# A change to a kernel

A Trainium2 kernel in Tile for eight cores. Each change is traced through the code before it is run; then its result is given, and at the end why.

## The inputs

From the reference program:

~~~python
D_MODEL = 1024
BATCH = 1
SEQ = 2048
DEPTH = 1
DEC_BATCH = 1
DEC_SEQ = 512
PAST_LEN = 128
N_META = 16
EPS = 1e-6
CONV_WIDTH = 3 * D_MODEL // 8
CONV_HEADS = 6
POOL_GROUPS = 4
POOL_WINDOWS = (2, 4, 8, 16)
POOL_WIDTH = 3 * D_MODEL // 8
POOL_GROUP_DIM = POOL_WIDTH // POOL_GROUPS
FOURIER_HEADS = 4
FOURIER_WIDTH = D_MODEL - CONV_WIDTH - POOL_WIDTH
FOURIER_HEAD_DIM = FOURIER_WIDTH // FOURIER_HEADS
MIX_WIDTH = CONV_WIDTH + POOL_WIDTH + FOURIER_WIDTH
IN_WIDTH = 3 * CONV_WIDTH + POOL_WIDTH + FOURIER_WIDTH
D_FF = -(-8 * D_MODEL // (3 * 256)) * 256
kernel_name = "hymba_conv_pool_fourier_encoder"
_drawn_inputs = setup_float32
def setup_float32(seed: int = 0) -> dict:
    key = jax.random.key(0)
    ks = jax.random.split(key, 16)
    f32 = jnp.float32
    nrm = lambda k, shape, s: jax.random.normal(k, shape, f32) * s
    return {
        "x_prompt": nrm(ks[0], (BATCH, SEQ, D_MODEL), 1.0),
        "x_sample": nrm(ks[1], (DEC_BATCH, DEC_SEQ, D_MODEL), 1.0),
        "meta_tokens": nrm(ks[2], (N_META, D_MODEL), 1.0),
        "norm1_g": 1.0 + nrm(ks[3], (DEPTH, D_MODEL), 0.02),
        "w_in": nrm(ks[4], (DEPTH, D_MODEL, IN_WIDTH), D_MODEL ** -0.5),
        "conv_w": nrm(ks[5], (DEPTH, 3, CONV_WIDTH), 3 ** -0.5),
        "pool_w": nrm(ks[6], (DEPTH, POOL_GROUPS, POOL_GROUP_DIM, POOL_GROUP_DIM), POOL_GROUP_DIM ** -0.5),
        "pool_scale": 1.0 + nrm(ks[7], (DEPTH, POOL_WIDTH), 0.1),
        "mix_g": 1.0 + nrm(ks[8], (DEPTH, MIX_WIDTH), 0.02),
        "w_out": nrm(ks[9], (DEPTH, MIX_WIDTH, D_MODEL), MIX_WIDTH ** -0.5),
        "norm2_g": 1.0 + nrm(ks[10], (DEPTH, D_MODEL), 0.02),
        "w_gate_up": nrm(ks[11], (DEPTH, D_MODEL, 2 * D_FF), D_MODEL ** -0.5),
        "w_down": nrm(ks[12], (DEPTH, D_FF, D_MODEL), D_FF ** -0.5),
        "final_g": 1.0 + nrm(ks[13], (D_MODEL,), 0.02),
    }
def setup_float32(seed=0):
    import zlib
    import numpy as np
    out = dict(_drawn_inputs(seed))
    spreads = {}
    factors = {'norm1_g': 2.941, 'mix_g': 3.879, 'norm2_g': 5.215, 'final_g': 2.739}
    for name, (base, spread) in spreads.items():
        noise = np.random.default_rng([zlib.crc32(name.encode()), seed]).standard_normal(out[name].shape)
        drawn = base * np.exp(spread * noise) if base else spread * noise
        out[name] = __import__('jax').numpy.asarray(drawn.astype(out[name].dtype))
    for name, factor in factors.items():
        out[name] = (out[name] * factor).astype(out[name].dtype)
    return out
def setup_inputs():
    return {k: jnp.asarray(v).astype(jnp.bfloat16) for k, v in setup_float32(0).items()}
~~~

## The kernel

This version passes the check below. Lines that stand in the diff are not repeated here, as marked.

~~~python
from contextlib import ExitStack
import ml_dtypes
import numpy as np
import concourse.bass as bass
from concourse import mybir
BF = mybir.dt.bfloat16
F32 = mybir.dt.float32
ACTF = mybir.ActivationFunctionType
ALU = mybir.AluOpType
D = 1024
LP, LS = 2064, 528
NP_, NS = 129, 33
NT = 2 * (NP_ + NS)
NG = NP_ + NS
EPS = 1e-6
NDFF = 2816
NF = NDFF // 128
# ... lines 18 to 24 stand in the diff
            j = i if r else i + 23
            if j < 128:
                a[i, j] = 1
        rev = np.zeros((128, 128))
        for i in range(128):
# ... lines 30 to 36 stand in the diff
            if 0 <= j <= 15:
                p2a[16 + q, 16 + j] = 1
        for q in range(48):
            i = q if r else q + 23
            if i < 48:
                p2b[32 + q, i] = 1
                if 8 <= i < 40:
                    p2c[32 + q, i - 8] = 1
            j = 47 - q if r else 54 - q
            if 0 <= j <= 47:
                p2b[80 + q, 48 + j] = 1
                if 7 <= j < 39:
                    p2c[80 + q, 32 + j - 7] = 1
        p3d = np.zeros((128, 96))
        p3a = np.zeros((128, 23))
        for i in range(31):
            p3d[i, 64 + i] = 1
        if r == 0:
            for m in range(16):
# ... lines 56 to 64 stand in the diff
    t0 = np.zeros((8, 128, NT), np.float64)
    for r in range(8):
        k = NP_ * r + 1 + np.arange(NP_)
        ks = NS * r + 1 + np.arange(NS)
        def cs(n, kk, length):
            ang = 2 * np.pi * ((n[:, None] * kk[None, :]) % length) / length
            return np.cos(ang) / np.sqrt(length), np.sin(ang) / np.sqrt(length)
        for s in range(8):
            n = NP_ * s + 1 + np.arange(128)
            c, q = cs(n, k, LP)
            tm[r, :, s, :NP_], tm[r, :, s, NP_:] = c, q
            n = NS * s + 1 + np.arange(32)
            n = np.concatenate([n, LS - n])
            c, q = cs(n, ks, LS)
            ts[r, :, s, :NS], ts[r, :, s, NS:] = c, q
        t0[r, :64, NP_:NG] = ts[r, :, 0, :NS]
        t0[r, :64, NG + NP_:] = ts[r, :, 0, NS:]
        n = np.array([NP_ * (i + 1) for i in range(15)] + [0])
        rows = 64 + np.array(list(range(15)) + [30])
        c, q = cs(n, k, LP)
        t0[r, rows, :NP_], t0[r, rows, NG:NG + NP_] = c, q
        n = np.array([NS * (i + 1) for i in range(15)] + [0])
        rows = 64 + np.array(list(range(15, 30)) + [30])
        c, q = cs(n, ks, LS)
        t0[r, rows, NP_:NG], t0[r, rows, NG + NP_:] = c, q
    b = ml_dtypes.bfloat16
    return tm.astype(b), ts.astype(b), t0.astype(b)
def _head_tables():
    a = np.arange(64)
    ang = 2 * np.pi * ((a[:, None] * a[None, :]) % 64) / 64
    out = np.zeros((128, 3, 128))
    for h in range(2):
        s = slice(64 * h, 64 * h + 64)
        out[s, 0, s] = np.cos(ang) / 8
# ... lines 99 to 123 stand in the diff
    groups = [list(range(8))]
    x, xs = ins["x_prompt"][0], ins["x_sample"][0]
    meta = ins["meta_tokens"]
# ... lines 127 to 149 stand in the diff
        psp = top.enter_context(tc.psum_pool(name="psp", bufs=8))
        def ps_tile():
            return psp.tile([128, 512], F32, name="ps")
        early = ExitStack()
# ... lines 154 to 199 stand in the diff
            sync.dma_start(out=wout[:, :, 512 * h:512 * h + 512], in_=wo_src[:, :, 512 * h:512 * h + 512])
        gu_src = w_gu.rearrange("(k p) c -> p k c", p=128)
        gut = []
        def load_gu(i):
            t = gup.tile([128, 8, 512], BF, name="gu")
            sync.dma_start(out=t[:, :, 0:256], in_=gu_src[:, :, 256 * i:256 * i + 256])
            sync.dma_start(out=t[:, :, 256:512], in_=gu_src[:, :, NDFF + 256 * i:NDFF + 256 * i + 256])
# ... lines 207 to 243 stand in the diff
        xo = per.tile([128, 8, NT], BF, name="xo")
        def outview(t, c0=0):
            return (t[:, c0:c0 + NT].rearrange("p (g c) -> p g c", g=2)[:, :, 0:NP_],
                    t[:, c0:c0 + NT].rearrange("p (g c) -> p g c", g=2)[:, :, NP_:NG])
        def inview(t):
            m = t[:, 2:288].rearrange("p (g c) -> p g c", g=2)[:, :, 6:6 + NP_]
            s = t[:, 290:384].rearrange("p (g c) -> p g c", g=2)[:, :, 6:6 + NS]
            return m, s
        for k in range(8):
# ... lines 253 to 329 stand in the diff
            return m, s
# ... lines 331 to 470 stand in the diff
            o = 128 * (f % 2)
            pg, pu = ps_tile(), ps_tile()
            for k in range(8):
# ... lines 474 to 479 stand in the diff
            act.activation(sg[:], gs[:], ACTF.Silu)
# ... lines 481 to 486 stand in the diff
            sq3 = late.tile([128, 8, 128], BF, name=f"sq3_{ci}")
            for j in range(8):
                ps = ps_tile()
                for f in range(NF):
                    pe.matmul(ps[:, 0:n], wdn[:, f, 128 * j:128 * j + 128], actT[:, f, c0:c1], start=(f == 0), stop=(f == NF - 1))
                h3f = wk.tile([128, 128], F32, name="h3f")
                for s0, s1, rev in SEGS[ci]:
                    o = h3f[:, s0:s1]
                    if rev:
                        o = o[:, ::-1]
                    dve.tensor_tensor(o, ps[:, s0:s1], h2[:, j, c0 + s0:c0 + s1], op=ALU.add)
                act.activation(sq3[:, j, :n], h3f[:, :n], ACTF.Square)
                dve.tensor_scalar(h3[:, j, :n], h3f[:, :n], gfin[:, j:j + 1], None, op0=ALU.mult)
            rp = ps_tile()
# ... lines 501 to 508 stand in the diff
                pe.matmul(tp[j // 4][0:n, 128 * (j % 4):128 * (j % 4) + 128], h3[:, j, :n], idt[:], start=True, stop=True)
            act.activation(ob[0:n, 0:512], tp[0][0:n, :], ACTF.Copy, scale=rr[0:n])
            dve.tensor_scalar(ob[0:n, 512:1024], tp[1][0:n, :], rr[0:n], None, op0=ALU.mult)
            orec = late.tile([128, 8, D], BF, name=f"orec_{ci}")
            with tc.collective(replica_groups=groups, shared_outs=[orec[0:n]], sems=1) as cc:
                (sem,) = cc.sems
                inc = cc.remote_dma_broadcast_einops(orec[0:n], ob[0:n, :], remote_sem=sem, repeat="R p f -> S p R f")
                cc.wait_inc(sem, inc, acquire=[orec[0:n]])
            emit_out(nc, outs, orec, ci)
def emit_out(nc, outs, orec, ci):
    o0, o1 = outs[0][0], outs[1][0]
    q = (nc.sync, nc.scalar)
    for r in range(8):
        e = q[r % 2]
        if ci == 0:
            lo = NP_ * r + 1 - 16
            s = max(0, -lo)
            e.dma_start(out=o0[lo + s:lo + 128, :], in_=orec[s:128, r, :])
        elif ci == 1:
            t = NP_ * r + 129 - 16
            e.dma_start(out=o0[t:t + 1, :], in_=orec[0:1, r, :])
            lo = NS * r + 1 - 16
            s = max(0, -lo)
            e.dma_start(out=o1[lo + s:lo + NS, :], in_=orec[1 + s:1 + NS, r, :])
            hi = LP - NP_ * r - 1 - 16
            e.dma_start(out=o0[hi - 93:hi + 1, :], in_=orec[34:128, r, :][:, :])
        else:
            hi = LP - NP_ * r - 95 - 16
            m = 35 if r < 7 else 34
            e.dma_start(out=o0[hi - m + 1:hi + 1, :], in_=orec[35 - m:35, r, :])
            hi = LS - NS * r - 1 - 16
            m = 33 if r < 7 else 32
            e.dma_start(out=o1[hi - m + 1:hi + 1, :], in_=orec[35 + 33 - m:68, r, :])
~~~

## The check

Each version is built for the chip and then run in the instruction-level simulator with its race detector on. The run must end, and the outputs must be finite and agree with the reference within bounds. A version can fail by a data race, a semaphore race, a deadlock, NaN or inf, wrong values, a read of memory that it has not written, or a refusal by the build. The simulator fills memory that was never written with NaN and refuses most reads of bytes that still belong to an earlier tile. Tile gives a tile its slot at its first write; tiles of one tag take their slots in the order in which the code first writes them, while other ready work may be reordered; a deadlock over slots is found when the kernel is built.

## Change 1, to the kernel above

~~~diff
--- before.py
+++ after.py
@@ -18,7 +18,7 @@
 def input_shard_spec():
     return {}
 def _perm_tables():
-    out = np.zeros((8, 128, 567), np.float32)
+    out = np.zeros((8, 128, 727), np.float32)
     for r in range(8):
         a = np.zeros((128, 128))
         for i in range(128):
@@ -30,7 +30,7 @@
             rev[i, 127 - i] = 1
         p2a = np.zeros((128, 32))
         p2b = np.zeros((128, 96))
-        p2c = np.zeros((128, 64))
+        p2c = np.zeros((128, 96))
         for q in range(16):
             p2a[q, q] = 1
             j = 15 - q if r else 22 - q
@@ -56,9 +56,9 @@
                 p3a[30 + m, m + 7] = 1
                 if m >= 1:
                     p3d[30 + m, m - 1] = 1
-        out[r] = np.concatenate([a, rev, p2a, p2b, p2c, p3d, p3a], axis=1)
+        out[r] = np.concatenate([a, rev, p2a, p2b, p2c, p3d, p3a, np.eye(128)], axis=1)
     return out.astype(ml_dtypes.bfloat16)
-PA, PJ, P2A, P2B, P2C, P3D, P3A = 0, 128, 256, 288, 384, 448, 544
+PA, PJ, P2A, P2B, P3D, P3A, PI = 0, 128, 256, 288, 480, 576, 599
 def _dft_tables():
     tm = np.zeros((8, 128, 8, 2 * NP_), np.float64)
     ts = np.zeros((8, 64, 8, 2 * NS), np.float64)
@@ -99,25 +99,61 @@
         out[s, 1, s] = np.sin(ang) / 8
         out[s, 2, s] = -np.sin(ang) / 8
     return out.astype(ml_dtypes.bfloat16)
-def _inv_counts():
-    out = np.zeros((8, 128, 3, NT), np.float32)
-    wins = (2, 4, 8, 16)
+BANDS = ((0, 0, NP_), (128, NP_ - 16, 16), (128, NG, NG), (256, NP_, NS), (256, NG + 97, 65))
+NB = sum(w for _, _, w in BANDS)
+def _band_tables():
+    out = np.zeros((8, 128, 4, NB), np.float64)
     for r in range(8):
-        pos = {}
-        for length, w, base in ((LP, NP_, 0), (LS, NS, NP_)):
-            n = w * r + 1 + np.arange(w)
-            pos[base] = (n, length)
-            pos[base + NG] = (length - n, length)
-        for base, (n, length) in pos.items():
-            for g, win in enumerate(wins):
-                left, right = win // 2, win - 1 - win // 2
-                cnt = np.minimum(n + right, length - 1) - np.maximum(n - left, 0) + 1
-                for f in range(96):
-                    row = 96 * g + f
-                    out[r, row % 128, row // 128, base:base + len(n)] = 1.0 / cnt
+        src = {}
+        for c in range(144):
+            src[c] = (0, NP_ * r - 7 + c)
+            src[144 + c] = (1, LP - 1 - NP_ * r - (c - 7))
+        for c in range(48):
+            src[288 + c] = (2, NS * r - 7 + c)
+            src[336 + c] = (3, LS - 1 - NS * r - (c - 7))
+        dst = {}
+        for j in range(NP_):
+            dst[j] = (0, NP_ * r + 1 + j)
+            dst[NG + j] = (1, LP - 1 - NP_ * r - j)
+        for j in range(NS):
+            dst[NP_ + j] = (2, NS * r + 1 + j)
+            dst[NG + NP_ + j] = (3, LS - 1 - NS * r - j)
+        where = {}
+        for c, s in src.items():
+            where[s] = c
+        for g, win in enumerate((2, 4, 8, 16)):
+            left, right = win // 2, win - 1 - win // 2
+            full = np.zeros((384, NT))
+            for o, (seg, n) in dst.items():
+                last = (LP if seg < 2 else LS) - 1
+                lo, hi = max(n - left, 0), min(n + right, last)
+                for m in range(lo, hi + 1):
+                    full[where[(seg, m)], o] = 1.0 / (hi - lo + 1)
+                full[where[(seg, n)], o] -= 1.0
+            c = 0
+            used = np.zeros_like(full)
+            for k0, o0, w in BANDS:
+                out[r, :, g, c:c + w] = full[k0:k0 + 128, o0:o0 + w]
+                used[k0:k0 + 128, o0:o0 + w] = 1
+                c += w
+            assert not (full * (1 - used)).any()
     return out
+def _mixer_tables():
+    tm, ts, t0 = _dft_tables()
+    tsf = np.zeros((8, 128, 8 * 2 * NS), np.float32)
+    tsf[:, :64] = ts.astype(np.float32).reshape(8, 64, -1)
+    hd = np.broadcast_to(_head_tables().astype(np.float32).reshape(1, 128, 384), (8, 128, 384))
+    parts = [tm.astype(np.float32).reshape(8, 128, -1), tsf, t0.astype(np.float32), hd,
+             _band_tables().reshape(8, 128, -1)]
+    return np.concatenate(parts, axis=2).astype(ml_dtypes.bfloat16)
+TS0 = 8 * 2 * NP_
+T00 = TS0 + 8 * 2 * NS
+HD0 = T00 + NT
+BD0 = HD0 + 384
+TABW = BD0 + 4 * NB
 SEGS = (((0, 128, False),), ((0, 34, False), (34, 128, True)), ((0, 35, True), (35, 68, True)))
 CHUNKS = ((0, 128), (128, 256), (256, NT))
+POOL_PIECES = ((0, 0, 0, 96, 0), (1, 1, 0, 32, 96), (2, 1, 32, 64, 0), (3, 2, 0, 64, 64), (4, 2, 64, 32, 0), (5, 3, 0, 96, 32))
 def kernel(tc, ins, outs):
     nc = tc.nc
     sync, gp, dve, act, pe = nc.sync, nc.gpsimd, nc.vector, nc.scalar, nc.tensor
@@ -127,23 +163,7 @@
     w_in, w_out = ins["w_in"][0], ins["w_out"][0]
     w_gu, w_dn = ins["w_gate_up"][0], ins["w_down"][0]
     c_perm = nc.inline_tensor(_perm_tables(), name="c_perm")
-    tm, ts, t0 = _dft_tables()
-    c_tm = nc.inline_tensor(tm, name="c_tm")
-    c_ts = nc.inline_tensor(ts, name="c_ts")
-    c_t0 = nc.inline_tensor(t0, name="c_t0")
-    c_head = nc.inline_tensor(_head_tables(), name="c_head")
-    c_inv = nc.inline_tensor(_inv_counts(), name="c_inv")
-    c_id = nc.inline_tensor(np.eye(128).astype(ml_dtypes.bfloat16), name="c_id")
-    pid = nc.partition_id()
-    first = pid > 0
-    def off(v, lo, hi):
-        return nc.s_assert_within(v, lo, hi, skip_runtime_bounds_check_because="the core index is 0..7, which gives exactly this range")
-    a0 = off(pid * 129 - first * 23, 0, 880)
-    a1 = off(pid * 129 + 105, 105, 1008)
-    b0 = off(1911 - pid * 129, 1008, 1911)
-    b1 = off(2032 + first * 7 - pid * 129, 1136, 2032)
-    sa = off(pid * 33 - first * 23, 0, 208)
-    sb = off(464 + first * 7 - pid * 33, 240, 464)
+    c_tab = nc.inline_tensor(_mixer_tables(), name="c_tab")
     with ExitStack() as top:
         per = top.enter_context(tc.sbuf_pool(name="per", bufs=1))
         gup = top.enter_context(tc.sbuf_pool(name="gup", bufs=5))
@@ -154,46 +174,59 @@
         ea = early.enter_context(tc.sbuf_pool(name="early", bufs=1))
         s1 = ExitStack()
         e1 = s1.enter_context(tc.sbuf_pool(name="e1", bufs=1))
-        perm = e1.tile([128, 567], BF, name="perm")
+        perm = per.tile([128, 727], BF, name="perm")
+        idt = perm[:, PI:PI + 128]
         T = [e1.tile([128, D], BF, name=f"T{i}") for i in range(4)]
-        gains = e1.tile([44, 128], BF, name="gains")
-        idt = per.tile([128, 128], BF, name="idt")
+        g1row = e1.tile([8, 128], BF, name="g1row")
+        gains = e1.tile([36, 128], BF, name="gains")
+        act.dma_start(out=g1row[:], in_=ins["norm1_g"][0].rearrange("(j p) -> j p", p=128))
+        sync.dma_start(out=T[3][0:15, :], in_=x[113:113 + 129 * 14 + 1:129, :])
+        gp.dma_start(out=T[3][30:46, :], in_=meta[:, :])
+        pid = nc.partition_id()
+        first = pid > 0
+        def off(v, lo, hi):
+            return nc.s_assert_within(v, lo, hi, skip_runtime_bounds_check_because="the core index is 0..7, which gives exactly this range")
+        a0 = off(pid * 129 - first * 23, 0, 880)
+        a1 = off(pid * 129 + 105, 105, 1008)
+        b0 = off(1911 - pid * 129, 1008, 1911)
+        b1 = off(2032 + first * 7 - pid * 129, 1136, 2032)
+        sa = off(pid * 33 - first * 23, 0, 208)
+        sb = off(464 + first * 7 - pid * 33, 240, 464)
+        act.dma_start(out=perm[:], in_=c_perm[bass.ds(pid, 1), :, :].rearrange("o p c -> (o p) c"))
         sync.dma_start(out=T[0][:], in_=x[bass.ds(a0, 128), :])
         act.dma_start(out=T[1][:], in_=x[bass.ds(b0, 128), :])
-        gp.dma_start(out=perm[:], in_=c_perm[bass.ds(pid, 1), :, :].rearrange("o p c -> (o p) c"))
         sync.dma_start(out=T[2][0:16, :], in_=x[bass.ds(a1, 16), :])
         act.dma_start(out=T[2][16:32, :], in_=x[bass.ds(b1, 16), :])
         sync.dma_start(out=T[2][32:80, :], in_=xs[bass.ds(sa, 48), :])
         act.dma_start(out=T[2][80:128, :], in_=xs[bass.ds(sb, 48), :])
-        sync.dma_start(out=T[3][0:15, :], in_=x[113:113 + 129 * 14 + 1:129, :])
-        act.dma_start(out=T[3][15:30, :], in_=xs[17:17 + 33 * 14 + 1:33, :])
-        gp.dma_start(out=T[3][30:46, :], in_=meta[:, :])
-        gp.dma_start(out=idt[:], in_=c_id[:, :])
-        for row, n, src in ((0, 8, ins["norm1_g"][0]), (8, 8, ins["mix_g"][0]), (16, 8, ins["norm2_g"][0]),
-                            (24, 8, ins["final_g"]), (32, 3, ins["pool_scale"][0])):
+        gp.dma_start(out=T[3][15:30, :], in_=xs[17:17 + 33 * 14 + 1:33, :])
+        for row, n, src in ((0, 8, ins["mix_g"][0]), (8, 8, ins["norm2_g"][0]),
+                            (16, 8, ins["final_g"]), (24, 3, ins["pool_scale"][0])):
             gp.dma_start(out=gains[row:row + n, :], in_=src.rearrange("(j p) -> j p", p=128))
-        gp.dma_start(out=gains[35:44, :], in_=ins["conv_w"][0].rearrange("t (j p) -> (t j) p", p=128))
-        win = ea.tile([128, 8, 1792], BF, name="win")
+        gp.dma_start(out=gains[27:36, :], in_=ins["conv_w"][0].rearrange("t (j p) -> (t j) p", p=128))
         win_src = w_in.rearrange("(k p) c -> p k c", p=128)
-        for lo, hi in ((1536, 1792), (1152, 1536), (0, 384), (768, 1152), (384, 768)):
-            sync.dma_start(out=win[:, :, lo:hi], in_=win_src[:, :, lo:hi])
-        tmt = ea.tile([128, 8, 2 * NP_], BF, name="tmt")
-        tst = ea.tile([64, 8, 2 * NS], BF, name="tst")
-        t0t = ea.tile([128, NT], BF, name="t0t")
-        head = ea.tile([128, 3, 128], BF, name="head")
-        inv = ea.tile([128, 3, NT], F32, name="inv")
-        gp.dma_start(out=tmt[:], in_=c_tm[bass.ds(pid, 1)].rearrange("o p s c -> (o p) s c"))
-        gp.dma_start(out=tst[:], in_=c_ts[bass.ds(pid, 1)].rearrange("o p s c -> (o p) s c"))
-        gp.dma_start(out=t0t[:], in_=c_t0[bass.ds(pid, 1)].rearrange("o p c -> (o p) c"))
-        gp.dma_start(out=head[:], in_=c_head[:, :, :])
-        gp.dma_start(out=inv[:], in_=c_inv[bass.ds(pid, 1)].rearrange("o p s c -> (o p) s c"))
-        pw = ea.tile([128, 3, 384], BF, name="pw")
-        gp.memset(pw[:], 0.0)
-        pool_w = ins["pool_w"][0]
-        for g, pieces in enumerate((((0, 0, 96, 0),), ((0, 96, 32, 0), (1, 0, 64, 32)),
-                                    ((1, 64, 64, 0), (2, 0, 32, 64)), ((2, 32, 96, 0),))):
-            for kt, p0, n, r0 in pieces:
-                gp.dma_start(out=pw[p0:p0 + n, kt, 96 * g:96 * g + 96], in_=pool_w[g, r0:r0 + n, :])
+        def load_win(name, lo, hi):
+            t = ea.tile([128, 8, hi - lo], BF, name=name)
+            sync.dma_start(out=t[:], in_=win_src[:, :, lo:hi])
+            return t
+        w_f = load_win("w_f", 1536, 1792)
+        w_xa = load_win("w_xa", 0, 384)
+        w_gc = load_win("w_gc", 768, 1152)
+        w_p = load_win("w_p", 1152, 1536)
+        ones = per.tile([128, 128], BF, name="ones")
+        dve.memset(ones[:], 1.0)
+        epst = per.tile([128, 1], F32, name="epst")
+        dve.memset(epst[:], EPS)
+        act.preload_act_table_set("natural_log_exp_and_others")
+        onef = per.tile([1, 1], F32, name="onef")
+        dve.memset(onef[:], 1.0)
+        tab = ea.tile([128, TABW], BF, name="tab")
+        gp.dma_start(out=tab[:], in_=c_tab[bass.ds(pid, 1), :, :].rearrange("o p c -> (o p) c"))
+        pw = ea.tile([96, 6, 128], BF, name="pw")
+        dve.memset(pw[:], 0.0)
+        for q, g, c, n, o in POOL_PIECES:
+            gp.dma_start(out=pw[:, q, o:o + n], in_=ins["pool_w"][0][g, :, c:c + n])
+        w_gb = load_win("w_gb", 384, 768)
         wout = ea.tile([128, 8, D], BF, name="wout")
         wo_src = w_out.rearrange("(k p) c -> p k c", p=128)
         for h in range(2):
@@ -207,37 +240,26 @@
             gut.append(t)
         for i in range(5):
             load_gu(i)
-        ones = per.tile([128, 128], BF, name="ones")
-        dve.memset(ones[:], 1.0)
-        ones3 = ea.tile([128, 384], F32, name="ones3")
-        dve.memset(ones3[:], 1.0)
-        epst = per.tile([128, 1], F32, name="epst")
-        dve.memset(epst[:], EPS)
-        gps = ps_tile()
-        pe.matmul(gps[:, 0:44], gains[0:44, :], idt[0:44, 0:44], start=True, stop=True)
-        gcol = per.tile([128, 44], F32, name="gcol")
-        dve.tensor_copy(gcol[:], gps[:, 0:44])
-        g1, gmix, g2, gfin, pscale, cw = (gcol[:, 0:8], gcol[:, 8:16], gcol[:, 16:24], gcol[:, 24:32],
-                                          gcol[:, 32:35], gcol[:, 35:44])
+        def rstd(out, mean_sq, scale):
+            n = out.shape[0]
+            act.activation(out, mean_sq, ACTF.Ln, bias=epst[0:n], scale=scale)
+            act.activation(out, out, ACTF.Exp, scale=-0.5)
         nrow = (128, 128, 128, 46)
         ms = e1.tile([128, 4], F32, name="ms")
+        dve.memset(ms[:], 0.0)
         junk = e1.tile([128, D], BF, name="junk")
-        for i in range(4):
-            act.activation(junk[:nrow[i], :], T[i][:nrow[i], :], ACTF.Square, accum_out=ms[:nrow[i], i:i + 1])
-        hl = e1.tile([128, 4, 2], BF, name="hl")
-        hlb = e1.tile([128, 4, 2, 128], BF, name="hlb")
-        for i in range(4):
-            n = nrow[i]
-            dve.tensor_copy(hl[:n, i, 0:1], ms[:n, i:i + 1])
-            dve.tensor_tensor(hl[:n, i, 1:2], ms[:n, i:i + 1], hl[:n, i, 0:1], op=ALU.subtract)
-            dve.tensor_copy(hlb[:n, i], hl[:n, i, :].unsqueeze(2).to_broadcast([n, 2, 128]))
+        for i in (3, 0, 1, 2):
+            act.activation(junk[:nrow[i], :], T[i][:nrow[i], :], ACTF.Square, scale=1.0 / 32, accum_out=ms[:nrow[i], i:i + 1])
+        g1ps = ps_tile()
+        pe.matmul(g1ps[:, 0:8], g1row[:], idt[0:8, 0:8], start=True, stop=True)
+        g1 = per.tile([128, 8], F32, name="g1")
+        dve.tensor_copy(g1[:], g1ps[:, 0:8])
         def perm_mm(out_full, lhs_of):
             pe.matmul(out_full[:, 0:128], lhs_of(0, 128), perm[:, PA:PA + 128], start=True, stop=False)
             pe.matmul(out_full[:, 160:288], lhs_of(1, 128), perm[:, PJ:PJ + 128], start=False, stop=False)
             pe.matmul(out_full[:, 128:160], lhs_of(2, 128), perm[:, P2A:P2A + 32], start=False, stop=False)
-            pe.matmul(out_full[:, 288:384], lhs_of(2, 128), perm[:, P2B:P2B + 96], start=False, stop=False)
+            pe.matmul(out_full[:, 288:480], lhs_of(2, 128), perm[:, P2B:P2B + 192], start=False, stop=False)
             pe.matmul(out_full[:, 384:480], lhs_of(3, 46), perm[0:46, P3D:P3D + 96], start=False, stop=False)
-            pe.matmul(out_full[:, 384:448], lhs_of(2, 128), perm[:, P2C:P2C + 64], start=False, stop=False)
             pe.matmul(out_full[:, 0:23], lhs_of(3, 46), perm[0:46, P3A:P3A + 23], start=False, stop=False)
             pe.matmul(out_full[:, 288:311], lhs_of(3, 46), perm[0:46, P3A:P3A + 23], start=False, stop=True)
         xg = ea.tile([128, 8, 480], BF, name="xg")
@@ -253,77 +275,60 @@
             tp = ps_tile()
             perm_mm(tp, lambda i, n: T[i][0:n, 128 * k:128 * k + 128])
             dve.tensor_scalar(xg[:, k, :], tp[:, 0:480], g1[:, k:k + 1], None, op0=ALU.mult)
-            om, os_ = outview(xo[:, k])
-            im, is_ = inview(tp)
-            act.copy(om, im)
-            act.copy(os_, is_)
+            for o, i in zip(outview(xo[:, k]), inview(tp)):
+                act.copy(o, i)
+        hl = e1.tile([128, 4, 2], BF, name="hl")
+        hlb = e1.tile([128, 4, 2, 128], BF, name="hlb")
+        dve.tensor_copy(hl[:, :, 0], ms[:])
+        dve.tensor_tensor(hl[:, :, 1], ms[:], hl[:, :, 0], op=ALU.subtract)
+        dve.tensor_copy(hlb[:], hl[:].unsqueeze(3).to_broadcast([128, 4, 2, 128]))
         rps = ps_tile()
-        def acc_perm(dst):
-            def mm(c0, c1, i, n, p0, start, stop):
-                pe.matmul(dst[:, c0:c1], hlb[0:n, i, 0, :], perm[0:n, p0:p0 + c1 - c0], start=start, stop=False)
-                pe.matmul(dst[:, c0:c1], hlb[0:n, i, 1, :], perm[0:n, p0:p0 + c1 - c0], start=False, stop=stop)
-            mm(0, 128, 0, 128, PA, True, False)
-            mm(160, 288, 1, 128, PJ, False, False)
-            mm(128, 160, 2, 128, P2A, False, False)
-            mm(288, 384, 2, 128, P2B, False, False)
-            mm(0, 23, 3, 46, P3A, False, False)
-            mm(288, 311, 3, 46, P3A, False, True)
-        acc_perm(rps)
-        rtok = ps_tile()
-        mfull = e1.tile([128, 4, 128], BF, name="mfull")
-        dve.memset(mfull[:], 0.0)
-        dve.tensor_copy(mfull[:, 0, 0:120], perm[:, PA + 8:PA + 128])
-        dve.tensor_copy(mfull[:, 1, 120:128], perm[:, P2A:P2A + 8])
-        dve.tensor_copy(mfull[0:46, 2, 0:15], perm[0:46, P3A + 8:P3A + 23])
-        dve.tensor_copy(mfull[:, 3, 0:9], perm[:, P2A + 16 + 7:P2A + 32])
-        m1b = e1.tile([128, 128], BF, name="m1b")
-        dve.memset(m1b[:], 0.0)
-        dve.tensor_copy(m1b[:, 9:128], perm[:, PJ:PJ + 119])
-        p2cz = e1.tile([128, 96], BF, name="p2cz")
-        dve.memset(p2cz[:], 0.0)
-        dve.tensor_copy(p2cz[:, 0:64], perm[:, P2C:P2C + 64])
-        def tok_acc(col, m, terms):
-            seq = [(lh, i, n, h) for lh, i, n in terms for h in range(2)]
-            for q, (lh, i, n, h) in enumerate(seq):
-                pe.matmul(rtok[0:m, col:col + 1], lh, hl[0:n, i, h:h + 1], start=(q == 0), stop=(q == len(seq) - 1))
-        tok_acc(0, 128, [(mfull[:, 0, :], 0, 128), (mfull[:, 1, :], 2, 128), (mfull[0:46, 2, :], 3, 46)])
-        tok_acc(1, 128, [(m1b[:], 1, 128), (mfull[:, 3, :], 2, 128)])
-        tok_acc(2, 96, [(p2cz[:], 2, 128), (perm[0:46, P3D:P3D + 96], 3, 46)])
-        rt = ea.tile([128, 4], F32, name="rt")
-        dve.memset(rt[:], 1.0)
-        act.activation(rt[:, 0:2], rtok[:, 0:2], ACTF.Sqrt, bias=epst[:], scale=1.0 / D)
-        act.activation(rt[0:96, 2:3], rtok[0:96, 2:3], ACTF.Sqrt, bias=epst[0:96], scale=1.0 / D)
-        dve.reciprocal(rt[:, 0:3], rt[:, 0:3])
-        dve.tensor_scalar(rt[:, 3:4], rt[:, 1:2], -1.0, None, op0=ALU.mult)
+        def acc(c0, w, i, n, p0, start=False, stop=False):
+            for h in range(2):
+                pe.matmul(rps[:, c0:c0 + w], hlb[0:n, i, h, :], perm[0:n, p0:p0 + w],
+                          start=start and h == 0, stop=stop and h == 1)
+        acc(0, 128, 0, 128, PA, start=True)
+        acc(160, 128, 1, 128, PJ)
+        acc(128, 32, 2, 128, P2A)
+        acc(288, 192, 2, 128, P2B)
+        acc(384, 96, 3, 46, P3D)
+        acc(0, 23, 3, 46, P3A)
+        acc(288, 23, 3, 46, P3A, stop=True)
+        R = ea.tile([128, 480], F32, name="R")
+        rstd(R[:], rps[:, 0:480], 1.0)
         xab = ps_tile()
+        for c0, o in ((8, 0), (151, 256)):
+            for k in range(8):
+                pe.matmul(xab[:, o:o + 256], xg[:, k, c0:c0 + 128], w_f[:, k, :], start=(k == 0 and o == 0), stop=(k == 7 and o == 256))
+        rtps = ps_tile()
+        TOK = ((8, 128), (151, 128), (384, 96), (0, 128), (128, 128), (256, 128))
+        for q, (c0, w) in enumerate(TOK):
+            pe.matmul(rtps[0:w, q:q + 1], R[0:1, c0:c0 + w], onef[:], start=(q == 0), stop=(q == 5))
         xd = ps_tile()
         for k in range(8):
-            pe.matmul(xab[:, 0:256], xg[:, k, 8:136], win[:, k, 1536:1792], start=(k == 0), stop=(k == 7))
-        for k in range(8):
-            pe.matmul(xab[:, 256:512], xg[:, k, 151:279], win[:, k, 1536:1792], start=(k == 0), stop=(k == 7))
-        for k in range(8):
-            pe.matmul(xd[0:96, 0:256], xg[:, k, 384:480], win[:, k, 1536:1792], start=(k == 0), stop=(k == 7))
+            pe.matmul(xd[0:96, 0:256], xg[:, k, 384:480], w_f[:, k, :], start=(k == 0), stop=(k == 7))
+        rt = ea.tile([128, 7], F32, name="rt")
+        dve.tensor_copy(rt[:, 0:2], rtps[:, 0:2])
+        dve.tensor_copy(rt[0:96, 2:3], rtps[0:96, 2:3])
+        dve.tensor_copy(rt[:, 3:6], rtps[:, 3:6])
+        dve.tensor_scalar(rt[:, 6:7], rt[:, 1:2], -1.0, None, op0=ALU.mult)
         pay = ea.tile([128, 768], BF, name="pay")
         dve.memset(pay[96:128, 512:768], 0.0)
-        xa_s = ea.tile([128, 256], F32, name="xa_s")
+        xa_s = e1.tile([128, 256], F32, name="xa_s")
         act.activation(xa_s[:], xab[:, 0:256], ACTF.Copy, scale=rt[:, 0:1])
         dve.scalar_tensor_tensor(pay[:, 0:256], xab[:, 256:512], rt[:, 1:2], xa_s[:], op0=ALU.mult, op1=ALU.add)
-        dve.scalar_tensor_tensor(pay[:, 256:512], xab[:, 256:512], rt[:, 3:4], xa_s[:], op0=ALU.mult, op1=ALU.add)
         act.activation(pay[0:96, 512:768], xd[0:96, 0:256], ACTF.Copy, scale=rt[0:96, 2:3])
+        dve.scalar_tensor_tensor(pay[:, 256:512], xab[:, 256:512], rt[:, 6:7], xa_s[:], op0=ALU.mult, op1=ALU.add)
         rec = ea.tile([128, 8, 768], BF, name="rec")
         with tc.collective(replica_groups=groups, shared_outs=[rec[:]], sems=1) as cc:
             (sem,) = cc.sems
             inc = cc.remote_dma_broadcast_einops(rec[:], pay[:], remote_sem=sem, repeat="R p f -> S p R f")
             cc.wait_inc(sem, inc, acquire=[rec[:]])
-        R = ea.tile([128, 384], F32, name="R")
-        act.activation(R[:], rps[:, 0:384], ACTF.Sqrt, bias=epst[:], scale=1.0 / D)
-        dve.reciprocal(R[:], R[:])
-        Ro = ea.tile([128, NT], F32, name="Ro")
-        rm, rs = inview(R)
-        om, os_ = outview(Ro)
-        gp.tensor_copy(om, rm)
-        gp.tensor_copy(os_, rs)
-        Rc2 = ea.tile([128, 332], F32, name="Rc2")
+        gps = ps_tile()
+        pe.matmul(gps[:, 0:36], gains[:], idt[0:36, 0:36], start=True, stop=True)
+        gcol = per.tile([128, 36], F32, name="gcol")
+        act.copy(gcol[:], gps[:, 0:36])
+        gmix, g2, gfin, pscale, cw = gcol[:, 0:8], gcol[:, 8:16], gcol[:, 16:24], gcol[:, 24:27], gcol[:, 27:36]
         def cin(t):
             m = t[:, 2:288].rearrange("p (g c) -> p g c", g=2)[:, :, 5:136]
             s = t[:, 290:384].rearrange("p (g c) -> p g c", g=2)[:, :, 5:40]
@@ -331,140 +336,168 @@
         def cpk(t):
             v = t[:, 0:332].rearrange("p (g c) -> p g c", g=2)
             return v[:, :, 0:131], v[:, :, 131:166]
+        Ro = ea.tile([128, NT], F32, name="Ro")
+        for o, i in zip(outview(Ro), inview(R)):
+            gp.tensor_copy(o, i)
+        Rc2 = ea.tile([128, 332], F32, name="Rc2")
         for o, i in zip(cpk(Rc2), cin(R)):
-            gp.tensor_tensor(o, i, i, op=ALU.mult)
+            dve.tensor_tensor(o, i, i, op=ALU.mult)
         s1.close()
         e2 = early.enter_context(tc.sbuf_pool(name="e2", bufs=2, reuse_waits="tile"))
-        dd = ea.tile([128, 3, NT], BF, name="dd")
-        pieces = {0: ((0, 96, 2), (96, 128, 4)), 1: ((0, 64, 4), (64, 128, 8)), 2: ((0, 32, 8), (32, 64, 16), (64, 128, 16))}
-        for t in range(3):
-            ps = ps_tile()
-            for k in range(8):
-                c0 = 1152 + 128 * t
-                pe.matmul(ps[:, 0:384], win[:, k, c0:c0 + 128], xg[:, k, 0:384], start=(k == 0), stop=(k == 7))
-            v = e2.tile([128, 384], F32, name="v")
-            cs = e2.tile([128, 385], F32, name="cs")
-            dsum = e2.tile([128, NT], F32, name="dsum")
-            dve.memset(cs[:, 0:1], 0.0)
-            dve.tensor_tensor(v[:], ps[:, 0:384], R[:], op=ALU.mult)
-            dve.tensor_tensor_scan(cs[:, 1:385], ones3[:], v[:], 0.0, op0=ALU.mult, op1=ALU.add)
-            for p0, p1, w in pieces[t]:
-                left = w // 2
-                for base, step, n, oc in ((0, 144, NP_, 0), (288, 48, NS, NP_)):
-                    hi0, lo0 = base + 8 + left, base + 8 - left
-                    for g in range(2):
-                        gp.tensor_tensor(dsum[p0:p1, NG * g + oc:NG * g + oc + n],
-                                         cs[p0:p1, hi0 + step * g:hi0 + step * g + n],
-                                         cs[p0:p1, lo0 + step * g:lo0 + step * g + n], op=ALU.subtract)
-            gp.tensor_tensor(dsum[:], dsum[:], inv[:, t], op=ALU.mult)
-            for o, a, b in zip(outview(dd[:, t]), outview(dsum[:]), inview(v[:])):
-                gp.tensor_tensor(o, a, b, op=ALU.subtract)
         mixin = ea.tile([128, 8, NT], F32, name="mixin")
-        def conv_mm(ps, c0):
+        def conv_mm(ps, w, t):
             (om, os_) = cpk(ps)
             for k in range(8):
                 im, is_ = cin(xg[:, k])
-                pe.matmul(om, win[:, k, c0:c0 + 128], im, start=(k == 0), stop=False)
-                pe.matmul(os_, win[:, k, c0:c0 + 128], is_, start=False, stop=(k == 7))
+                wk_ = w[:, k, 128 * t:128 * t + 128]
+                pe.matmul(om, wk_, im, start=(k == 0), stop=False)
+                pe.matmul(os_, wk_, is_, start=False, stop=(k == 7))
         ys = []
-        for t in range(3):
+        def conv_tile(t):
             pxa = ps_tile()
-            conv_mm(pxa, 128 * t)
-            xas = e2.tile([128, 332], F32, name="xas")
-            dve.tensor_tensor(xas[:], pxa[:, 0:332], Rc2[:], op=ALU.mult)
+            conv_mm(pxa, w_xa, t)
+            v = e2.tile([128, 336], F32, name="v")
+            dve.tensor_tensor(v[:, 0:332], pxa[:, 0:332], Rc2[:], op=ALU.mult)
             pgc = ps_tile()
-            conv_mm(pgc, 768 + 128 * t)
-            dve.tensor_tensor(xas[:], pgc[:, 0:332], xas[:], op=ALU.mult)
+            conv_mm(pgc, w_gc, t)
+            dve.tensor_tensor(v[:, 0:332], pgc[:, 0:332], v[:, 0:332], op=ALU.mult)
             y = e2.tile([128, 2, 164], F32, name="y")
-            p2 = xas[:].rearrange("p (g c) -> p g c", g=2)
-            dve.tensor_scalar(y[:], p2[:, :, 1:165], cw[:, 3 + t:4 + t], None, op0=ALU.mult)
-            for g in range(2):
-                wl = cw[:, t:t + 1] if g == 0 else cw[:, 6 + t:7 + t]
-                wr = cw[:, 6 + t:7 + t] if g == 0 else cw[:, t:t + 1]
-                dve.scalar_tensor_tensor(y[:, g], p2[:, g, 0:164], wl, y[:, g], op0=ALU.mult, op1=ALU.add)
-                dve.scalar_tensor_tensor(y[:, g], p2[:, g, 2:166], wr, y[:, g], op0=ALU.mult, op1=ALU.add)
+            act.activation(y[:], v[:, 0:332].rearrange("p (g c) -> p g c", g=2)[:, :, 1:165], ACTF.Copy, scale=cw[:, 3 + t:4 + t])
+            pl = v[:].rearrange("p (g c) -> p g c", g=2)[:, :, 0:164]
+            pr = v[:, 2:330].rearrange("p (g c) -> p g c", g=2)
+            dve.scalar_tensor_tensor(y[:], pl, cw[:, t:t + 1], y[:], op0=ALU.mult, op1=ALU.add)
+            dve.scalar_tensor_tensor(y[:], pr, cw[:, 6 + t:7 + t], y[:], op0=ALU.mult, op1=ALU.add)
             yr = ea.tile([128, NT], F32, name=f"yr{t}")
             om, os_ = outview(yr)
             rm, rs = outview(Ro)
             gp.tensor_tensor(om, y[:, :, 0:NP_], rm, op=ALU.mult)
             gp.tensor_tensor(os_, y[:, :, 131:164], rs, op=ALU.mult)
             ys.append(yr)
+        conv_tile(0)
+        xp = ea.tile([128, 3, 384], BF, name="xp")
+        for q in range(3):
+            ps = ps_tile()
+            for k in range(8):
+                pe.matmul(ps[:, 0:384], xg[:, k, 128 * q:128 * q + 128], w_p[:, k, :], start=(k == 0), stop=(k == 7))
+            act.activation(xp[:, q], ps[:, 0:384], ACTF.Copy, scale=rt[:, 3 + q:4 + q])
+        conv_tile(1)
+        conv_tile(2)
+        dd = ea.tile([96, 4, NT], BF, name="dd")
+        for g in range(4):
+            ps = ps_tile()
+            c = BD0 + g * NB
+            for q, (k0, o0, w) in enumerate(BANDS):
+                pe.matmul(ps[0:96, o0:o0 + w], xp[:, k0 // 128, 96 * g:96 * g + 96], tab[:, c:c + w],
+                          start=(q == 0), stop=(q == len(BANDS) - 1))
+                c += w
+            (act.copy if g % 2 else dve.tensor_copy)(dd[:, g], ps[0:96, 0:NT])
+        mixb = ea.tile([128, 8, NT], BF, name="mixb")
+        def square(t):
+            sqm = e2.tile([128, NT], BF, name="sqm", bufs=3)
+            act.activation(sqm[:], mixin[:, t], ACTF.Square)
+            return sqm
+        def branch_norm(lo, sq, width):
+            ps = ps_tile()
+            for q, s in enumerate(sq):
+                pe.matmul(ps[:, 0:NT], ones[:], s[:], start=(q == 0), stop=(q == len(sq) - 1))
+            rr = ea.tile([128, NT], F32, name=f"rr{lo}")
+            rstd(rr[:], ps[:, 0:NT], 1.0 / width)
+            for t in range(lo, lo + len(sq)):
+                dve.scalar_tensor_tensor(mixb[:, t], mixin[:, t], gmix[:, t:t + 1], rr[:], op0=ALU.mult, op1=ALU.mult)
+        psq = []
+        for j in range(3):
+            ps = ps_tile()
+            for h in range(2):
+                q = 2 * j + h
+                pe.matmul(ps[:, 0:NT], pw[:, q, :], dd[:, POOL_PIECES[q][1], :], start=(h == 0), stop=(h == 1))
+            act.activation(mixin[:, 3 + j], ps[:, 0:NT], ACTF.Copy, scale=pscale[:, j:j + 1])
+            psq.append(square(3 + j))
+        def gate_b(t):
+            ps = ps_tile()
+            om, os_ = outview(ps)
+            for k in range(8):
+                im, is_ = inview(xg[:, k])
+                w = w_gb[:, k, 128 * t:128 * t + 128]
+                pe.matmul(om, w, im, start=(k == 0), stop=False)
+                pe.matmul(os_, w, is_, start=False, stop=(k == 7))
+            dve.tensor_tensor(mixin[:, t], ps[:, 0:NT], ys[t][:], op=ALU.mult)
+        gate_b(0)
+        branch_norm(3, psq, 384)
         csd = ea.tile([128, 2, NT], BF, name="csd")
+        tmv = tab[:, 0:TS0].rearrange("p (s c) -> p s c", s=8)
+        tsv = tab[0:64, TS0:T00].rearrange("p (s c) -> p s c", s=8)
+        hv = tab[:, HD0:BD0].rearrange("p (s c) -> p s c", s=3)
         for ft in range(2):
             ps = ps_tile()
             f0 = 128 * ft
-            pe.matmul(ps[:, 0:NT], rec[0:96, 0, 512 + f0:512 + f0 + 128], t0t[0:96, :], start=True, stop=False)
+            pe.matmul(ps[:, 0:NT], rec[0:96, 0, 512 + f0:512 + f0 + 128], tab[0:96, T00:HD0], start=True, stop=False)
             for s in range(8):
-                pe.matmul(ps[:, 0:NP_], rec[:, s, f0:f0 + 128], tmt[:, s, 0:NP_], start=False, stop=False)
-                pe.matmul(ps[:, NG:NG + NP_], rec[:, s, 256 + f0:256 + f0 + 128], tmt[:, s, NP_:], start=False, stop=False)
+                pe.matmul(ps[:, 0:NP_], rec[:, s, f0:f0 + 128], tmv[:, s, 0:NP_], start=False, stop=False)
+                pe.matmul(ps[:, NG:NG + NP_], rec[:, s, 256 + f0:256 + f0 + 128], tmv[:, s, NP_:], start=False, stop=False)
             sv = ps[:, 0:NT].rearrange("p (g c) -> p g c", g=2)[:, :, NP_:NG]
             for s in range(1, 8):
                 pe.matmul(sv, rec[0:64, s, 512 + f0:512 + f0 + 128],
-                          tst[:, s, :].rearrange("p (g c) -> p g c", g=2), start=False, stop=(s == 7))
+                          tsv[:, s, :].rearrange("p (g c) -> p g c", g=2), start=False, stop=(s == 7))
             act.copy(csd[:, ft], ps[:, 0:NT])
+        gate_b(1)
+        fsq = []
         for ft in range(2):
             ps = ps_tile()
-            pe.matmul(ps[:, 0:NG], head[:, 0, :], csd[:, ft, 0:NG], start=True, stop=False)
-            pe.matmul(ps[:, NG:NT], head[:, 0, :], csd[:, ft, 0:NG], start=False, stop=False)
-            pe.matmul(ps[:, 0:NG], head[:, 2, :], csd[:, ft, NG:NT], start=False, stop=False)
-            pe.matmul(ps[:, NG:NT], head[:, 1, :], csd[:, ft, NG:NT], start=False, stop=True)
+            pe.matmul(ps[:, 0:NG], hv[:, 0, :], csd[:, ft, 0:NG], start=True, stop=False)
+            pe.matmul(ps[:, NG:NT], hv[:, 0, :], csd[:, ft, 0:NG], start=False, stop=False)
+            pe.matmul(ps[:, 0:NG], hv[:, 2, :], csd[:, ft, NG:NT], start=False, stop=False)
+            pe.matmul(ps[:, NG:NT], hv[:, 1, :], csd[:, ft, NG:NT], start=False, stop=True)
             act.copy(mixin[:, 6 + ft], ps[:, 0:NT])
-        for j in range(3):
-            ps = ps_tile()
-            ks = {0: (0, 1), 1: (0, 1, 2), 2: (1, 2)}[j]
-            for q, kt in enumerate(ks):
-                pe.matmul(ps[:, 0:NT], pw[:, kt, 128 * j:128 * j + 128], dd[:, kt, :], start=(q == 0), stop=(q == len(ks) - 1))
-            act.activation(mixin[:, 3 + j], ps[:, 0:NT], ACTF.Copy, scale=pscale[:, j:j + 1])
-        for t in range(3):
-            ps = ps_tile()
-            om, os_ = outview(ps)
-            for k in range(8):
-                im, is_ = inview(xg[:, k])
-                w = win[:, k, 384 + 128 * t:512 + 128 * t]
-                pe.matmul(om, w, im, start=(k == 0), stop=False)
-                pe.matmul(os_, w, is_, start=False, stop=(k == 7))
-            dve.tensor_tensor(mixin[:, t], ps[:, 0:NT], ys[t][:], op=ALU.mult)
-        mixb = ea.tile([128, 8, NT], BF, name="mixb")
-        for lo, hi, width in ((3, 6, 384), (6, 8, 256), (0, 3, 384)):
-            ps = ps_tile()
-            for t in range(lo, hi):
-                sqm = e2.tile([128, NT], BF, name="sqm")
-                act.activation(sqm[:], mixin[:, t], ACTF.Square)
-                pe.matmul(ps[:, 0:NT], ones[:], sqm[:], start=(t == lo), stop=(t == hi - 1))
-            rr = ea.tile([128, NT], F32, name=f"rr{lo}")
-            act.activation(rr[:], ps[:, 0:NT], ACTF.Sqrt, bias=epst[:], scale=1.0 / width)
-            dve.reciprocal(rr[:], rr[:])
-            for t in range(lo, hi):
-                dve.scalar_tensor_tensor(mixb[:, t], mixin[:, t], gmix[:, t:t + 1], rr[:], op0=ALU.mult, op1=ALU.mult)
+            fsq.append(square(6 + ft))
+        gate_b(2)
+        branch_norm(6, fsq, 256)
+        asq = [square(t) for t in range(3)]
         h2 = per.tile([128, 8, NT], F32, name="h2")
         hg = per.tile([128, 8, NT], BF, name="hg")
         sq2 = per.tile([128, 8, NT], BF, name="sq2")
-        for jg in ((0, 1, 2, 3, 4, 5), (6, 7)):
-            pss = {j: ps_tile() for j in jg}
-            for part in ((3, 4, 5), (6, 7), (0, 1, 2)):
-                for j in jg:
-                    for k in part:
-                        pe.matmul(pss[j][:, 0:NT], wout[:, k, 128 * j:128 * j + 128], mixb[:, k],
-                                  start=(k == 3), stop=(k == 2))
-            for j in jg:
-                dve.tensor_tensor(h2[:, j], pss[j][:, 0:NT], xo[:, j], op=ALU.add)
-                act.activation(hg[:, j], h2[:, j], ACTF.Copy, scale=g2[:, j:j + 1])
-                act.activation(sq2[:, j], h2[:, j], ACTF.Square)
+        pss = {j: ps_tile() for j in range(6)}
+        def wo_mm(j, part):
+            for k in part:
+                pe.matmul(pss[j][:, 0:NT], wout[:, k, 128 * j:128 * j + 128], mixb[:, k], start=(k == 3), stop=(k == 2))
+        def finish_h2(j):
+            dve.tensor_tensor(h2[:, j], pss[j][:, 0:NT], xo[:, j], op=ALU.add)
+            act.activation(hg[:, j], h2[:, j], ACTF.Copy, scale=g2[:, j:j + 1])
+        def sq_h2(j):
+            act.activation(sq2[:, j], h2[:, j], ACTF.Square)
+        for j in range(6):
+            wo_mm(j, (3, 4, 5))
+            if j == 2:
+                branch_norm(0, asq, 384)
+        for j in range(6):
+            wo_mm(j, (6, 7))
+        for j in range(6):
+            wo_mm(j, (0, 1, 2))
+            finish_h2(j)
+        for j in range(3):
+            sq_h2(j)
+        for j in (6, 7):
+            pss[j] = ps_tile()
+            wo_mm(j, (3, 4, 5, 6, 7, 0, 1, 2))
+            finish_h2(j)
+            sq_h2(j - 3)
+        for j in (5, 6, 7):
+            sq_h2(j)
         early.close()
         late = top.enter_context(tc.sbuf_pool(name="late", bufs=1, reuse_waits="tile"))
         wk = top.enter_context(tc.sbuf_pool(name="wk", bufs=3, reuse_waits="tile"))
-        for i in range(5, NF // 2):
-            load_gu(i)
         wdn = late.tile([128, NF, D], BF, name="wdn")
         wd_src = w_dn.rearrange("(k p) c -> p k c", p=128)
-        for q in range(11):
-            act.dma_start(out=wdn[:, 2 * q:2 * q + 2, :], in_=wd_src[:, 2 * q:2 * q + 2, :])
-        rps2 = ps_tile()
-        for j in range(8):
-            pe.matmul(rps2[:, 0:NT], ones[:], sq2[:, j], start=(j == 0), stop=(j == 7))
+        def load_dn(a, b):
+            sync.dma_start(out=wdn[:, a:b, :], in_=wd_src[:, a:b, :])
+        for i in range(5, NF // 2):
+            load_dn(4 * (i - 5), min(4 * (i - 4), NF))
+            load_gu(i)
         r2 = late.tile([128, NT], F32, name="r2")
-        act.activation(r2[:], rps2[:, 0:NT], ACTF.Sqrt, bias=epst[:], scale=1.0 / D)
-        dve.reciprocal(r2[:], r2[:])
+        def norm2():
+            ps = ps_tile()
+            for j in range(8):
+                pe.matmul(ps[:, 0:NT], ones[:], sq2[:, j], start=(j == 0), stop=(j == 7))
+            rstd(r2[:], ps[:, 0:NT], 1.0 / D)
         actT = late.tile([128, NF, NT], BF, name="actT")
         for f in range(NF):
             t = gut[f // 2]
@@ -474,6 +507,9 @@
                 pe.matmul(pg[:, 0:NT], t[:, k, o:o + 128], hg[:, k], start=(k == 0), stop=(k == 7))
             for k in range(8):
                 pe.matmul(pu[:, 0:NT], t[:, k, 256 + o:384 + o], hg[:, k], start=(k == 0), stop=(k == 7))
+            if f == 0:
+                norm2()
+                act.preload_act_table_set("silu_and_others")
             gs = wk.tile([128, NT], F32, name="gs")
             dve.tensor_tensor(gs[:], pg[:, 0:NT], r2[:], op=ALU.mult)
             sg = wk.tile([128, NT], BF, name="sg")
@@ -481,6 +517,7 @@
             us = wk.tile([128, NT], BF, name="us")
             dve.tensor_tensor(us[:], pu[:, 0:NT], r2[:], op=ALU.mult)
             dve.tensor_tensor(actT[:, f], sg[:], us[:], op=ALU.mult)
+        act.preload_act_table_set("natural_log_exp_and_others")
         for ci, (c0, c1) in enumerate(CHUNKS):
             n = c1 - c0
             h3 = late.tile([128, 8, 128], BF, name=f"h3_{ci}")
@@ -501,8 +538,7 @@
             for j in range(8):
                 pe.matmul(rp[0:n, 0:1], sq3[:, j, :n], ones[:, 0:1], start=(j == 0), stop=(j == 7))
             rr = late.tile([128, 1], F32, name=f"rr_{ci}")
-            act.activation(rr[0:n], rp[0:n, 0:1], ACTF.Sqrt, bias=epst[0:n], scale=1.0 / D)
-            dve.reciprocal(rr[0:n], rr[0:n])
+            rstd(rr[0:n], rp[0:n, 0:1], 1.0 / D)
             ob = late.tile([128, D], BF, name=f"ob_{ci}")
             tp = [ps_tile(), ps_tile()]
             for j in range(8):
~~~

### Trace

1. Hunks in order.
 - `_perm_tables`: 567 to 727 columns; `p2c` padded to 96; an identity appended; offsets renamed.
 - `_inv_counts` goes; `BANDS`, `_band_tables`, `_mixer_tables` and `POOL_PIECES` come.
 - Loads: `perm` moves to `per`, `idt` becomes its slice; `g1row`, 36-row `gains`, five `w_*` tiles, one `tab`, `pw` as [96,6,128].
 - Norm 1: `ms` scaled in the Square, `rstd` by Ln/Exp, `R` 480 wide, `rt` by fp32 matmul from `R`.
 - Conv with swapped views, pooling by band matmuls, `sqm` with three buffers, reordered output projection.
 - Late: `wdn` loads on sync, `norm2` inside f == 0, table preloads, `rstd` in the tail.

2. Perm offsets. Widths 128+128+32+96+96+96+23+128 = 727. Starts are 0, 128, 256, 288, (384), 480, 576, 599, equal to the seven constants. `perm[:, P2B:P2B + 192]` spans p2b and p2c into columns 288 to 479; p2c's old 64 columns fall on 384 to 447 and the rest are zero. This equals the two old matmuls.

3. Gains. Rows 0, 8, 16 and 24 (8, 8, 8, 3 long), then `gains[27:36]` with nine rows. Views `0:8, 8:16, 16:24, 24:27, 27:36` agree. `g1` comes from `g1row[:]` against `idt[0:8, 0:8]`, with `perm` loaded by DMA first. All K rows are written.

4. Does `ms` have unwritten rows? T[3] has 46 rows, so `ms[46:128, 3]` is written only by `dve.memset(ms[:], 0.0)`, which precedes the Squares. `hl` and `hlb` then read all 128 rows legally, and the matmul for i=3 takes only 46. Scale 1/32 squared is 1/1024, so the sum is already the mean; `rstd(R[:], rps[:, 0:480], 1.0)` must not divide again and does not. The broadcast copy has partition plus three free dims, which fits the 4-D layout.

5. Coverage of `rps`: 0-128 (start), 160-288, 128-160, 288-480, then additions at 384-480, 0-23 and 288-311. All 480 columns are written. The Trainium skill's PSUM page states that `first_mm` clears the bits of the whole bank, later matmuls overwriting where clear and adding where set. A source-less column gives Ln(1e-6), then Exp(6.9), about 1000: finite, and multiplied by zero data.

6. `xab`: start only for o=0, k=0; at o=256, k=0 the bits are clear, so it overwrites. `rtps`: `R[0:1, c0:c0 + w]` as lhsT with K=1, `onef` as rhs, both F32, output [w,1]. All rows of `R` are equal because the lhsT of `rps` is a broadcast, so row 0 suffices. q=0 writes 128 partitions and clears every quadrant; q=2 writes 96. `rt[0:96, 2:3]` is copied and only `rt[0:96, 2:3]` is read. Column 6 is minus column 1, used for the difference payload. The Bass material admits fp32 matmuls, which load their own weights. Closed.

7. Table sizes: 8*258 = 2064, +528 = 2592, +324 = 2916, +384 = 3300. NB = 129+16+162+33+65 = 405, so TABW = 4920. The concatenation order is tm, ts, t0, head, bands, the same as the views. `tsv` takes rows 0:64, where `tsf[:, :64]` holds data.

8. Do the bands cover the windows, or does the assert fire? Segment 0: output j sits at source j+8; the widest window is rows j to j+15. Rows up to 127 use band (0,0,129); rows from 128 need j ≥ 113: (128,113,16). Segment 1: centre 144+j+7, window 144+j to 144+j+15; rows below 256 use (128,162,162); rows from 256 need j ≥ 97: (256,259,65). Segment 2 rows 288-335: outputs 129-161 in (256,129,33). Segment 3: outputs 291-323, inside 259-323. For r=7, n=1032, n+7=1039 and source c=143 is 903-7+143=1039, so the key exists. For r=0, n=1, `max(n - left, 0)` gives position 0 at c=7. No miss, no assertion.

9. Band accumulation: q=0 starts 0-128 on 96 partitions; 113-128 adds; 162-323 and 129-161 overwrite; 259-323 adds. Union 0-323. The lhsT `xp[:, k0 // 128, 96 * g:...]` has tokens on partitions, already scaled by `rt[:, 3 + q]` from columns 0, 128 and 256 of `R`. Table entries such as 1/2-1 and 1/16-1 are exact in bf16; edge counts round by under half a percent.

10. Pool pieces: j=0 takes g0 at 0-95 and g1[0:32] at 96; j=1 takes g1[32:96] at 0 and g2[0:64] at 64; j=2 takes g2[64:96] at 0 and g3 at 32. q = 2j+h matches, and the `memset` fills the rest.

11. Conv views: `pl` reads 0-163 and 168-331 of the 336-wide `v`; `pr` reads 2-165 and 166-329. Old group 1 used 166-329 with cw[6+t] and 168-331 with cw[t]; identical. Is unwritten 332-335 read? `[:, :, 0:164]` ends at 331. Closed.

12. `sqm`, three slots: three pool squares, freed by `branch_norm(3)`; two Fourier squares, freed by `branch_norm(6)`; then three for `asq`. Each release precedes the next need in code. PSUM: pss 0-2, the norm tile, pss 3-5 make seven of eight; pss[6] follows `finish_h2(0..5)`. `wo_mm` starts only at k=3 and ends at k=2 in both orders. `sq_h2` covers 0-2, 3, 4, 5-7.

13. Sync queue: could a `load_dn` behind a blocked `load_gu(5)` hang? Tile 0 of `gu` is freed by f=0 and f=1, which need `hg`, `r2` and gu tiles only, not `wdn`. The slices are 0-4, 4-8, 8-12, 12-16, 16-20, 20-22. `r2` is written by `norm2()` before `gs` reads it, and `sq2` is complete. No cycle.

14. Space, late phase. per: 5184+10368+5184+5184, perm about 1472, small tiles about 512, so 27904. gup 40960. late: 45056+14272+18432+49152+1312+96 = 128320. wk about 9504. Sum about 206688 of about 212,800 bytes usable. Early phase: ea near 112000, plus per, gup and e1 (about 14000), near 195000. Both fit.

15. Neighbours: `rstd` runs Ln then Exp in place on ACT under Tile's dependencies. The `xg` and `xo` readers of one bank are on DVE and ACT, and Tile serialises them per bank. gp touches only SBUF (`Ro`, `yr`). No DVE instruction takes two PSUM inputs. The preload set names and the per-tile `bufs=3` argument are builder interfaces that the Trainium skill does not settle; natural_log_exp is a named set there.

16. No fault was found. The riskiest new access is the band matmul reading `xp` and `tab`; it closes on `assert not (full * (1 - used)).any()` and the column union of step 9. The forecast is a pass, with residual doubt about builder interfaces and bf16 rounding of `xp`.

Verdict before the run: it passes the check (chance of passing: 87 in 100).

### Result

The version passed the check.

## Why change 1 passed

A near version read memory that it had not written, or went out of bounds:

~~~text
concourse.bass_interp.WorkerFailure: Worker process crashed during simulation: 2 (exit code 1), 5 (exit code 1)
Worker 2 raised RuntimeError: Attempt to read data for sbuf tensor Ro_363 (id: 42) accessed memory that's uninitialized
(The other workers' errors are in this exception's `raised`, and on stderr.)
~~~

From that version to this one:

~~~diff
--- before.py
+++ after.py
@@ -338,4 +338,6 @@
             return v[:, :, 0:131], v[:, :, 131:166]
         Ro = ea.tile([128, NT], F32, name="Ro")
+        for o, i in zip(outview(Ro), inview(R)):
+            gp.tensor_copy(o, i)
         Rc2 = ea.tile([128, 332], F32, name="Rc2")
         for o, i in zip(cpk(Rc2), cin(R)):
@@ -373,6 +375,4 @@
             ys.append(yr)
         conv_tile(0)
-        for o, i in zip(outview(Ro), inview(R)):
-            gp.tensor_copy(o, i)
         xp = ea.tile([128, 3, 384], BF, name="xp")
         for q in range(3):
~~~

The place where the near version broke is `Ro`. It is read inside `conv_tile`, by `rm, rs = outview(Ro)` and the two `gp.tensor_tensor` multiplies that write `yr`. The definition prints no write of `Ro`; its only writers are the loop `for o, i in zip(outview(Ro), inview(R)):` with `gp.tensor_copy(o, i)`.

In the passing version that loop stands before the first call, `conv_tile(0)`. Both views of `Ro` together cover all 324 columns (two groups of 129 + 33), and `R` is written earlier by `rstd(R[:], rps[:, 0:480], 1.0)`. Tile tracks each read against the accesses coded so far, so all three calls get a dependency on these copies.

The near version moves only this loop to just after `conv_tile(0)`. A writer coded later cannot supply an earlier read; it can only be placed behind it. Its message, "sbuf tensor Ro_363 ... uninitialized", names that tile. It does not name the instruction, which is likely the first `yr` multiply in `conv_tile(0)`. The rule, that bytes must be written before the first read in code order, comes from the code and the check; the message shows it enforced.

The trace in hindsight. The forecast was right, but the decisive read was never closed. Step 15 mentions `Ro` only to say that Pool touches SBUF, step 11 checks the conv views of `v` without the `Ro` operand, and step 16 ranks the band matmul as riskiest. The recounts agree: perm 727, NB 405, TABW 4920, r=7 source 1039, late total 206688 of about 212,800 bytes.

The pass settles step 15's open doubt over the preload set names and `bufs=3`, which the build accepted, and step 16's over bf16 rounding of `xp`, within this check's bounds. The first doubt was left as unknown builder behaviour; for the second the trace worked out no bound. The run settles nothing about the chip.

To carry over. When a change moves a tile's fill near a helper that reads the tile by closure, find the helper's first call, not its definition, and check that every byte it reads is written by code above that call.
